# A change to a kernel

A Trainium2 kernel in Tile for eight cores. Each change is traced through the code before it is run; then its result is given, and at the end why.

## The inputs

From the reference program:

~~~python
D_MODEL = 1024
BATCH = 1
SEQ = 1024
DEPTH = 2
GRID_W = 64
CTX_LEN = 256
EPS = 1e-6
DN_HEADS = 4
DN_DK = 128
DN_DV = 128
DN_CHUNK = 64
DN_CONV_W = 3
QK_W = DN_HEADS * DN_DK
V_W = DN_HEADS * DN_DV
QKV_W = 2 * QK_W + V_W
POOL_WINDOWS = (2, 4, 8, 16)
POOL_GROUP = D_MODEL // 8
POOL_WIDTH = len(POOL_WINDOWS) * POOL_GROUP
MIX_WIDTH = V_W + POOL_WIDTH
EVEN_IN = QKV_W + V_W + 4 * DN_HEADS + POOL_WIDTH
SC_CONV_W = 3
N_EXPERTS = 16
D_EXPERT = D_MODEL // 2
EC_CAPACITY_FACTOR = 2
N_EVEN = (DEPTH + 1) // 2
N_ODD = DEPTH // 2
kernel_name = "hybrid_dit_deltanet_pool_shortconv_ecmoe"
_drawn_inputs = setup_float32
def setup_float32(seed: int = 0) -> dict:
    key = jax.random.key(0)
    ks = jax.random.split(key, 24)
    f32 = jnp.float32
    D = D_MODEL
    nrm = lambda k, shape, s: jax.random.normal(k, shape, f32) * s
    dt = jnp.exp(jax.random.uniform(ks[10], (N_EVEN, 2, DN_HEADS), f32, math.log(1e-3), math.log(1e-1)))
    return {
        "x": nrm(ks[0], (BATCH, SEQ, D), 1.0),
        "c": nrm(ks[1], (BATCH, D), 1.0),
        "ctx": nrm(ks[2], (BATCH, CTX_LEN, D), 1.0),
        "c_ctx": nrm(ks[3], (D,), 1.0),
        "ada_w": nrm(ks[4], (DEPTH, D, 6 * D), 0.5 * D ** -0.5),
        "ada_b": nrm(ks[5], (DEPTH, 6 * D), 0.02),
        "norm_mix": 1.0 + nrm(ks[6], (DEPTH, D), 0.02),
        "norm_ffn": 1.0 + nrm(ks[7], (DEPTH, D), 0.02),
        "norm_final": 1.0 + nrm(ks[8], (D,), 0.02),
        "ev_w_in": nrm(ks[9], (N_EVEN, D, EVEN_IN), D ** -0.5),
        "dn_conv": nrm(ks[11], (N_EVEN, DN_CONV_W, QKV_W), DN_CONV_W ** -0.5),
        "dn_a_log": jnp.log(jax.random.uniform(ks[12], (N_EVEN, 2, DN_HEADS), f32, 1.0, 16.0)),
        "dn_dt_bias": dt + jnp.log(-jnp.expm1(-dt)),
        "dn_norm": 1.0 + nrm(ks[13], (N_EVEN, DN_DV), 0.02),
        "pool_w": nrm(ks[14], (N_EVEN, len(POOL_WINDOWS), POOL_GROUP, POOL_GROUP), POOL_GROUP ** -0.5),
        "pool_scale": 1.0 + nrm(ks[15], (N_EVEN, POOL_WIDTH), 0.1),
        "ev_w_out": nrm(ks[16], (N_EVEN, MIX_WIDTH, D), MIX_WIDTH ** -0.5),
        "sc_w_in": nrm(ks[17], (N_ODD, D, 3 * D), D ** -0.5),
        "sc_conv": nrm(ks[18], (N_ODD, SC_CONV_W, D), SC_CONV_W ** -0.5),
        "sc_w_out": nrm(ks[19], (N_ODD, D, D), D ** -0.5),
        "router": nrm(ks[20], (DEPTH, D, N_EXPERTS), D ** -0.5),
        "w_gate": nrm(ks[21], (DEPTH, N_EXPERTS, D, D_EXPERT), D ** -0.5),
        "w_up": nrm(ks[22], (DEPTH, N_EXPERTS, D, D_EXPERT), D ** -0.5),
        "w_down": nrm(ks[23], (DEPTH, N_EXPERTS, D_EXPERT, D), D_EXPERT ** -0.5),
    }
def setup_float32(seed=0):
    import zlib
    import numpy as np
    out = dict(_drawn_inputs(seed))
    spreads = {}
    factors = {'ctx': 6.469,
     'c_ctx': 8.0,
     'norm_mix': 3.894,
     'norm_ffn': 6.113,
     'norm_final': 3.005,
     'dn_norm': 8.0}
    for name, (base, spread) in spreads.items():
        noise = np.random.default_rng([zlib.crc32(name.encode()), seed]).standard_normal(out[name].shape)
        drawn = base * np.exp(spread * noise) if base else spread * noise
        out[name] = __import__('jax').numpy.asarray(drawn.astype(out[name].dtype))
    for name, factor in factors.items():
        out[name] = (out[name] * factor).astype(out[name].dtype)
    return out
def setup_inputs():
    return {k: jnp.asarray(v).astype(jnp.bfloat16) for k, v in setup_float32(0).items()}
~~~

## The kernel

This version passes the check below. Parts that the changes do not touch are left out, as marked.

~~~python
from contextlib import ExitStack
import numpy as np
import concourse.bass as bass
from concourse import mybir
from concourse.libnrt import PhysicalAddress, get_dma_mask_from_physical, logical_to_physical_core_id
F32 = mybir.dt.float32
BF = mybir.dt.bfloat16
F16 = mybir.dt.float16
AF = mybir.ActivationFunctionType
ALU = mybir.AluOpType
AX = mybir.AxisListType
RG = [list(range(8))]
EPS = 1e-6
C8 = ("core_a", "core_b", "hbm")
def input_shard_spec():
    return {
        "ada_w": (None, C8, None),
        "c": (None, C8),
        "c_ctx": (C8,),
        "dn_a_log": (None, "hbm", ("core_a", "core_b")),
        "dn_dt_bias": (None, "hbm", ("core_a", "core_b")),
        "w_gate": (None, C8, None, None),
        "w_up": (None, C8, None, None),
        "w_down": (None, C8, None, None),
    }
def dbg(tc, name, ap):
    pass
# ... lines 28 to 42 left out
        lo = np.clip(t - w // 2, 0, 64)
        hi = np.clip(t + w - w // 2, 0, 64)
# ... lines 45 to 53 left out
def kernel(tc, ins, outs):
    import ml_dtypes
    nc = tc.nc
    V, S, G, T, Y = nc.vector, nc.scalar, nc.gpsimd, nc.tensor, nc.sync
# ... lines 58 to 65 left out
    hd = pid // 2
# ... lines 67 to 69 left out
    def gather(dst, src, pat, kind="repeat"):
        with tc.collective(replica_groups=RG, shared_outs=[dst], sems=1) as cc:
            inc = cc.remote_dma_broadcast_einops(dst, src, remote_sem=cc.sems[0], **{kind: pat})
            cc.wait_inc(cc.sems[0], inc, acquire=[dst])
    def after(a, b):
        tc.add_manual_dep(a.ins, b.ins.name, mybir.DependencyInfo(mybir.DependencyClass.NoSync, mybir.DependencyReason.DATA), reason="order")
    es = ExitStack()
    pp = es.enter_context(tc.sbuf_pool(name="pp", bufs=1))
    psp = es.enter_context(tc.psum_pool(name="ps", bufs=8))
    def ps(dt=F32, n=512):
        return psp.tile([128, n], dt, name="ps", tag="ps")
# ... lines 81 to 87 left out
    cc2 = pp.tile([128, 2], BF, name="cc2")
    Y.dma_start(out=cc2[:, 0:1], in_=ins["c"][0:1, :].rearrange("o p -> p o"))
    Y.dma_start(out=cc2[:, 1:2], in_=ins["c_ctx"][:].rearrange("(p o) -> p o", o=1))
    adaw = pj.tile([128, 6144], BF, name="adaw", tag="adaw")
    Y.dma_start(out=adaw[:, 0:2048], in_=ins["ada_w"][0, :, 0:2048])
    cst = pp.tile([128, 12 * 128], BF, name="cst")
    Y.dma_start(out=cst[:], in_=c_b16[:, :])
    rowsA = pp.tile([128, 128], BF, name="rowsA")
# ... lines 96 to 98 left out
    wq = pj.tile([128, 8, 386], BF, name="wq")
    wi = ins["ev_w_in"][0].rearrange("(k p) c -> p k c", p=128)
    wg16 = pj.tile([128, 8, 16], BF, name="wg16")
    Y.dma_start(out=wg16[:], in_=wi[:, :, 2048:2064])
    perm = pp.tile([128, 128], BF, name="perm")
# ... lines 104 to 106 left out
    def loadx(c):
        if c < 2:
            b = c + dr * (1 - 2 * c)
            src = ins["ctx"][0, bass.ds(b * 128, 128), :]
        else:
            b = (c - 2) + dr * (7 - 2 * (c - 2))
            src = ins["x"][0, bass.ds(b * 128, 128), :]
        xtc = pj.tile([128, 1024], BF, name="xt", tag="xt", bufs=6)
        xts[c] = xtc
        Y.dma_start(out=xtc[:], in_=src)
    for c in (2, 3):
        loadx(c)
    rowsB = pp.tile([38, 128], BF, name="rowsB")
# ... lines 120 to 123 left out
    onesb = pp.tile([128, 128], BF, name="onesb")
    V.memset(onesb[:], 1.0)
    ones16 = pp.tile([128, 128], F16, name="ones16")
    V.memset(ones16[:], 1.0)
    onesf = pp.tile([128, 128], F32, name="onesf")
    V.memset(onesf[:], 1.0)
    nhalf = pp.tile([128, 16], F32, name="nhalf")
    V.memset(nhalf[:], -0.5)
    epsc = pp.tile([128, 1], F32, name="epsc")
    V.memset(epsc[:], EPS)
    phalf = pp.tile([128, 16], F32, name="phalf")
    V.memset(phalf[:], 0.5)
    def rsq(dst, src, scale):
        n = src.shape[1]
        t = pp.tile([128, 16], F32, name="rsqt", tag="rsqt", bufs=4)
        V.tensor_scalar(t[:, 0:n], src, scale, EPS, op0=ALU.mult, op1=ALU.add)
        G.tensor_tensor(out=dst, in0=t[:, 0:n], in1=nhalf[:, 0:n], op=ALU.pow)
    adA = pp.tile([128, 16, 2], F32, name="adA")
    adAr = pp.tile([128, 8, 32], F32, name="adAr")
    colA = pp.tile([128, 128], F32, name="colA")
    colB = pp.tile([128, 38], F32, name="colB")
    colB16 = pp.tile([128, 33], F16, name="colB16")
    colBb = pp.tile([128, 33], BF, name="colBb")
    mdA = pp.tile([128, 16, 2], F32, name="mdA")
    mixT = mp.tile([128, 8, 128], F16, name="mixT")
    QH = mp.tile([128, 1280], F16, name="QH")
    KH = mp.tile([128, 1280], F16, name="KH")
    VH = mp.tile([128, 1280], F16, name="VH")
    rstdx = mp.tile([128, 10], F32, name="rstdx")
    gatec = mp.tile([128, 10, 2], F32, name="gatec")
    DU = mp.tile([128, 10, 128], F32, name="DU")
    qdE = mp.tile([128, 10, 128], F16, name="qdE")
    h16 = mp.tile([128, 8, 128], F16, name="h16")
    wx = pj.tile([128, 8, 386], F16, name="wx")
    wc = pj.tile([128, 8, 386], F16, name="wc", tag="wc")
    bh = pj.tile([128, 8, 4], BF, name="bh")
    xT = pj.tile([128, 8, 1280], BF, name="xT")
    ssx = pj.tile([128, 10], F32, name="ssx")
    rb = pj.tile([128, 1280], F32, name="rb", tag="rb")
    rsh = pj.tile([128, 2, 10], BF, name="rsh")
    up = cv.tile([128, 3, 1284], F16, name="up")
    dg = cv.tile([128, 9, 128], F16, name="dg")
    bcv = cv.tile([128, 3, 2], F32, name="bcv")
    scd = pp.tile([128, 24, 128], BF, name="scd")
    sm = lambda nm: mp.tile([128, 10], F32, name=nm)
    v3 = lambda p, n: p[:, 0:128 * n].rearrange("p (c t) -> p c t", t=128)
    groups = [(0, 256, wc, 1), (256, 512, wx, 259), (768, 512, wx, 771)]
    csh = pp.tile([128, 4], BF, name="csh")
    def ada_part(w, j0, j1, dst, nv):
        p = ps()
        for j in range(j0, j1):
            T.matmul(p[:, 4 * (j - j0):4 * (j - j0) + 4], lhsT=w[:, 128 * j:128 * j + 128], rhs=csh[:], start=True, stop=True)
        n = j1 - j0
        m1 = pp.tile([128, 48, 4], F32, name="adam", tag="adam", bufs=2)
        V.tensor_copy(m1[:, 0:n, :], p[:, 0:4 * n].rearrange("p (a b) -> p a b", b=4))
        V.tensor_add(dst, m1[:, 0:n, 0:nv], m1[:, 0:n, 2:2 + nv])
    def AB(sc, sh, nrm, nm):
        a = pp.tile([128, 8], F32, name=nm + "a")
        V.scalar_tensor_tensor(a[:], sc, 1.0, nrm, op0=ALU.add, op1=ALU.mult)
        return a, sh
    def xsq(c):
        jk = pj.tile([128, 1024], BF, name="jk", tag="jk", bufs=1)
        S.activation(jk[:], xts[c][:], AF.Square, accum_out=ssx[:, c:c + 1])
    def xtr(c):
        p = ps(BF, 1024)
        for k in range(8):
            T.transpose(p[:, 128 * k:128 * k + 128], xts[c][:, 128 * k:128 * k + 128], perm[:])
        V.tensor_copy(xT[:, :, 128 * c:128 * c + 128], p[:].rearrange("p (k t) -> p k t", k=8))
    def rstds(c0, n):
        sl = slice(c0, c0 + n)
        rsq(rstdx[:, sl], ssx[:, sl], 1.0 / 1024)
        V.tensor_copy(rsh[:, 0, sl], rstdx[:, sl])
        V.tensor_sub(rsh[:, 1, sl], rstdx[:, sl], rsh[:, 0, sl])
    def rbrow(c0, n):
        p = ps()
        for c in range(n):
            for v in range(2):
                T.matmul(p[:, 128 * c:128 * c + 128], lhsT=rsh[:, v, c0 + c:c0 + c + 1].broadcast_to([128, 128]), rhs=perm[:], start=(v == 0), stop=(v == 1))
        S.copy(rb[:, 128 * c0:128 * (c0 + n)], p[:, 0:128 * n])
    pend = []
    def evac():
        for a in pend:
            V.tensor_mul(*a)
        pend.clear()
    def project(g, bs, now=True):
        (t0, n, w, u0) = groups[g]
        for b in bs:
            p = ps()
            for k in range(8):
                T.matmul(p[:, 0:n], lhsT=w[:, k, off(b):off(b) + 128], rhs=xT[:, k, t0:t0 + n], start=(k == 0), stop=(k == 7))
            pend.append((up[:, b, u0:u0 + n], p[:, 0:n], rb[:, t0:t0 + n]))
            if now:
                evac()
    rowp = {}
    def decayA(c0, n):
        p = rowp[c0] = ps()
        for i in range(n):
            T.matmul(p[:, 128 * i:128 * i + 128], lhsT=ld[:, c0 + i:c0 + i + 1].broadcast_to([128, 128]), rhs=triuf[:], start=(i == 0), stop=(i == n - 1), skip_group_check=True)
        if c0:
            S.activation(qdE[:, c0:c0 + n, :], v3(p, n), AF.Exp)
    def decayB(c0, n):
        p = rowp[c0]
        T.matmul(v3(p, n), lhsT=identb, rhs=nmask.unsqueeze(1).broadcast_to([128, n, 128]), start=False, stop=True, skip_group_check=True)
        for i in range(n):
            c = c0 + i
            S.activation(DU[:, c, :], p[:, 128 * i:128 * i + 128], AF.Exp, bias=ngam[:, c:c + 1])
    ET = mybir.EngineType
    es_man = ExitStack()
    es_man.enter_context(tc.manual_schedule(engines={ET.PE, ET.Activation, ET.DVE}))
    ccf = pp.tile([128, 2], F32, name="ccf")
    V.tensor_scalar(ccf[:], cc2[:], -80.0, None, op0=ALU.max)
    cs = pp.tile([128, 2], F32, name="cs")
# ... lines 236 to 249 left out
    ab = pp.tile([128, 2], BF, name="ab")
    gl(G.dma_start(out=ab[:, 0:1], in_=ins["dn_a_log"][:, 0, :].partition_broadcast(128).rearrange("p a b -> p (a b)")))
    gl(G.dma_start(out=ab[:, 1:2], in_=ins["dn_dt_bias"][:, 0, :].partition_broadcast(128).rearrange("p a b -> p (a b)")))
    identf = pp.tile([128, 128], F32, name="identf")
    gl(G.tensor_copy(identf[:], identb))
    ident16 = pp.tile([128, 128], F16, name="ident16")
    gl(G.tensor_copy(ident16[:], identb))
    rev16 = pp.tile([128, 128], F16, name="rev16")
    gl(G.tensor_copy(rev16[:], cst[:, 384:512]))
    triuf = pp.tile([128, 128], F32, name="triuf")
    gl(G.tensor_copy(triuf[:], cst[:, 128:256]))
    permf = pp.tile([128, 128], F32, name="permf")
    gl(G.tensor_copy(permf[:], perm[:]))
    iorf = pp.tile([128, 128], F32, name="iorf")
    gl(G.iota(iorf[:], [[1, 128]], base=0, channel_multiplier=0, allow_small_or_imprecise_dtypes=True))
    tinyu = pp.tile([128, 128], F32, name="tinyu")
    gl(G.tensor_scalar(tinyu[:], striub, 1e-37, 1.0, op0=ALU.mult, op1=ALU.mult))
    iorow = pp.tile([128, 128], F16, name="iorow")
    gl(G.tensor_copy(iorow[:], iorf[:]))
    for b in (1, 0, 2):
        Y.dma_start(out=wq[:, :, off(b):off(b) + 128], in_=wi[:, :, bass.ds(hd * 128 + 512 * b, 128)])
        if b == 1:
            loadx(4)
# ... lines 273 to 275 left out
    for t in range(3):
        tap = t + dr * (2 - 2 * t)
        Y.dma_start(
            out=rowsB[3 * t:3 * t + 3, :],
            in_=ins["dn_conv"][0, bass.ds(tap, 1), :].rearrange("o (b c) -> (o b) c", b=3)[:, bass.ds(hd * 128, 128)],
        )
    for c in range(6, 10):
        loadx(c)
    xown = mp.tile([128, 1024], BF, name="xown")
    gl(Y.dma_start(out=xown[:], in_=ins["x"][0, bass.ds(pid * 128, 128), :]))
    plm = mp.tile([128, 4, 128], F16, name="plm")
    gl(Y.dma_start(out=plm[:], in_=c_pool[:, :].rearrange("p (g c) -> p g c", g=4)))
    pwb = mp.tile([128, 4, 128], BF, name="pwb")
    gl(Y.dma_start(out=pwb[:], in_=ins["pool_w"][0].rearrange("g c d -> c g d")))
    adaw1 = pj.tile([128, 6144], BF, name="adaw1")
    gl(Y.dma_start(out=adaw[:, 2048:6144], in_=ins["ada_w"][0, :, 2048:6144]))
    gl(Y.dma_start(out=adaw1[:], in_=ins["ada_w"][1]))
    wzp = mp.tile([128, 8, 1024], BF, name="wzp", tag="wzp")
# ... lines 294 to 305 left out
    V.tensor_reduce(mdA[:].rearrange("p a b -> p (a b)"), adAr[:].rearrange("p r f -> p f r"), axis=AX.X, op=ALU.add)
    V.tensor_add(mdA[:], mdA[:], colA[:, 0:16].unsqueeze(2).broadcast_to([128, 16, 2]))
    A1x, B1x = AB(mdA[:, 8:16, 0], mdA[:, 0:8, 0], colA[:, 96:104], "m1x")
    A1c, B1c = AB(mdA[:, 8:16, 1], mdA[:, 0:8, 1], colA[:, 96:104], "m1c")
# ... lines 310 to 329 left out
    sso = mp.tile([128, 1], F32, name="sso")
    jk = pj.tile([128, 1024], BF, name="jk", tag="jk", bufs=1)
# ... lines 332 to 340 left out
    rso = mp.tile([128, 1], F32, name="rso")
# ... lines 342 to 348 left out
    for v in range(4):
        for k in range(8):
            T.matmul(pg[:, 2 * v:2 * v + 2], lhsT=bh[:, k, v:v + 1].broadcast_to([128, 128]), rhs=wq[:, k, 384:386], start=(k == 0), stop=(k == 7))
    project(1, (2,))
    pB = ps(BF, 1024)
# ... lines 354 to 359 left out
    gb4 = pj.tile([128, 4, 2], F32, name="gb4")
    V.tensor_copy(gb4[:], pg[:, 0:8].rearrange("p (a b) -> p a b", b=2))
    gbi = pj.tile([128, 2, 2], F32, name="gbi")
    V.tensor_add(gbi[:], gb4[:, 0:2, :], gb4[:, 2:4, :])
    abf = mp.tile([128, 2], F32, name="abf")
    V.tensor_copy(abf[:], ab[:])
    V.tensor_add(gbi[:, :, 1:2], gbi[:, :, 1:2], abf[:, 1:2].unsqueeze(1).broadcast_to([128, 2, 1]))
    rsp = pj.tile([128, 10], F32, name="rsp")
    V.tensor_copy(rsp[:], prs[:, 0:10])
    V.tensor_mul(gatec[:], pgt[:, 0:20].rearrange("p (c g) -> p c g", g=2), rsp[:].unsqueeze(2).broadcast_to([128, 10, 2]))
    V.tensor_add(gatec[:, 0:2, :], gatec[:, 0:2, :], gbi[:, 1:2, :].broadcast_to([128, 2, 2]))
    V.tensor_add(gatec[:, 2:10, :], gatec[:, 2:10, :], gbi[:, 0:1, :].broadcast_to([128, 8, 2]))
    beta, ld, tA, tB = sm("beta"), sm("ld"), sm("tA"), sm("tB")
    V.tensor_scalar(beta[:], gatec[:, :, 0], -80.0, None, op0=ALU.max)
    V.tensor_scalar(tA[:], gatec[:, :, 1], -1.0, None, op0=ALU.mult)
    V.tensor_tensor(out=tB[:], in0=tA[:], in1=gatec[:, :, 1], op=ALU.min)
    ea = mp.tile([128, 1], F32, name="ea")
# ... lines 377 to 379 left out
    S.activation(tB[:], tB[:], AF.Ln, bias=1.0)
    V.tensor_tensor(out=dg[:], in0=ident16[:].unsqueeze(1).broadcast_to([128, 9, 128]), in1=colB16[:, 0:9].unsqueeze(2).broadcast_to([128, 9, 128]), op=ALU.mult)
    project(0, (1, 0, 2))
    rbrow(6, 4)
# ... lines 384 to 403 left out
    xn = mp.tile([128, 1024], F16, name="xn")
# ... lines 405 to 410 left out
    adB = pp.tile([128, 80], F32, name="adB")
    ada_part(adaw, 16, 48, adB[:, 0:32].unsqueeze(2), 1)
    ada_part(adaw1, 0, 48, adB[:, 32:80].unsqueeze(2), 1)
    adBr = mp.tile([128, 640], F32, name="adBr", tag="sz")
    adBv = adBr[:].rearrange("p (r f) -> p r f", r=8)
    gather(adBv, adB[:], "R p f -> S p R f")
    mdB = pp.tile([128, 80], F32, name="mdB")
    bs4 = pj.tile([128, 3, 4], F32, name="bs4")
    V.tensor_copy(bs4[:], pb[:, 0:12].rearrange("p (a b) -> p a b", b=4))
    bsum = pj.tile([128, 3, 2], F32, name="bsum")
    V.tensor_add(bsum[:], bs4[:, :, 0:2], bs4[:, :, 2:4])
    bneg = pj.tile([128, 3, 2], F32, name="bneg")
# ... lines 423 to 425 left out
    wsum = pj.tile([128, 3], F32, name="wsum")
    V.tensor_add(wsum[:], colB[:, 0:3], colB[:, 3:6])
    V.tensor_add(wsum[:], wsum[:], colB[:, 6:9])
    V.tensor_mul(bcv[:], bsum[:], wsum[:].unsqueeze(2).broadcast_to([128, 3, 2]))
    project(2, (0,))
    decayB(0, 2)
# ... lines 432 to 438 left out
    pss = psp.tile([128, 512], F32, name="pss", tag="ps")
    rqs, skb, rki = sm("rqs"), sm("skb"), sm("rki")
    def conv(b):
        H = (QH, KH, VH)[b]
        sqs = []
        for (t0, n, w, u0) in groups:
# ... lines 445 to 449 left out
            if b < 2:
                sq = cv.tile([128, 512], BF, name="sq", tag="sq", bufs=3)
                lsq.append(V.tensor_mul(sq[:, 0:n], H[:, t0:t0 + n], H[:, t0:t0 + n]))
                sqs.append((sq, t0, n))
        return sqs
    def sumsq(b, sqs):
        for (sq, t0, n) in sqs:
            for i in range(n // 128):
                c = 16 * (1 - b) + t0 // 128 + i
                T.matmul(pss[:, c:c + 1], lhsT=sq[:, 128 * i:128 * i + 128], rhs=onesb[:, 0:1], start=True, stop=True)
        ssb = sm(f"ss{b}")
        if b == 1:
            V.tensor_scalar(ssb[:], pss[:, 0:10], EPS, None, op0=ALU.add)
# ... lines 463 to 472 left out
    es_dl = ExitStack()
    dp = es_dl.enter_context(tc.sbuf_pool(name="dl", bufs=1, reuse_waits="tile"))
    wts = {}
    def load_expert(layer, nm, gate=None):
        src, sh = {"wut": ("w_up", [128, 2, 8, 512]), "wgt": ("w_gate", [128, 2, 8, 512]), "wdt": ("w_down", [128, 2, 4, 1024])}[nm]
        t = pe.tile(sh, BF, name=nm, tag=nm)
        for e in range(2):
            if gate is not None:
                V.tensor_copy(t[0:1, e, 0, 0:1], gate)
            Y.dma_start(out=t[:, e], in_=ins[src][layer, e].rearrange("(k p) f -> p k f", p=128))
        wts.setdefault(layer, {})[nm] = t
    rtb = []
    for layer in range(2):
        rt = pp.tile([128, 8, 16], BF, name="rt", tag="rt", bufs=2)
        Y.dma_start(out=rt[:], in_=ins["router"][layer].rearrange("(k p) e -> p k e", p=128))
        rtb.append(rt)
    for nm in ("wut", "wgt", "wdt"):
        load_expert(0, nm)
    big = lambda nm, dt=F16, n=128, tag=None: dp.tile([128, 10, n], dt, name=nm, tag=tag or nm)
    QS = ((0, 4), (4, 3), (7, 3))
    bc = lambda m, n=10: m.unsqueeze(1).broadcast_to([128, n, 128])
    sb = lambda m, c0, n: m[:, c0:c0 + n].unsqueeze(2).broadcast_to([128, n, 128])
    prp = []
    def hilo(col):
        hl = pp.tile([128, 2, 8], BF, name="hl", tag="hl", bufs=9)
        V.tensor_copy(hl[:, 0, :], col)
        V.tensor_sub(hl[:, 1, :], col, hl[:, 0, :])
        return hl
    def rowform(col, nm, hl=None, behind=None):
        r = prp[0].tile([128, 1024], F32, name="row" + nm, tag="row" + nm, bufs=1)
        if hl is None:
            hl = hilo(col)
        for q in range(2):
            p = ps()
            for k in range(4):
                for v in range(2):
                    op = T.matmul(p[:, 128 * k:128 * k + 128], lhsT=hl[:, v, 4 * q + k:4 * q + k + 1].broadcast_to([128, 128]), rhs=identb, start=(v == 0), stop=(v == 1))
                    if behind is not None:
                        after(op, behind)
            S.copy(r[:, 512 * q:512 * q + 512], p[:])
        return r
    def brow(hl, layer):
        pbr = ps()
        for k in range(8):
            for v in range(2):
                T.matmul(pbr[:, 0:16], lhsT=hl[:, v, k:k + 1].broadcast_to([128, 128]), rhs=rtb[layer][:, k, :], start=(k == 0 and v == 0), stop=(k == 7 and v == 1))
        BR = pp.tile([128, 16], F32, name=f"BR{layer}")
        V.tensor_copy(BR[:], pbr[:, 0:16])
        return BR
    l1r = {}
    def prep1():
        A2, B2 = AB(mdB[:, 64:72], mdB[:, 56:64], colA[:, 120:128], "m21")
        for nm, col in (("g1", mdB[:, 48:56]), ("A2", A2[:]), ("B2", B2), ("g2", mdB[:, 72:80])):
            l1r[nm + "hl"] = hilo(col)
    def row1(nm, behind=None):
        l1r[nm] = rowform(None, nm, l1r[nm + "hl"], behind)
    U = big("U")
    QK = big("QK")
    X = big("X")
    Yt = big("Yt")
    KV = big("KV", F16, 256)
    Kd = big("Kd")
    Pn = big("Pn")
    Ums = [None] + [big(f"Um{lv}") for lv in range(1, 7)]
    def prep(q):
        c0, n = QS[q]
        p = ps()
        for i in range(n):
            k_ = KH[:, 128 * (c0 + i):128 * (c0 + i) + 128]
            T.matmul(p[:, 128 * i:128 * i + 128], lhsT=k_, rhs=k_, start=True, stop=True)
        sl = slice(c0, c0 + n)
        for i in range(n):
            c = c0 + i
            V.scalar_tensor_tensor(U[:, c, :], p[:, 128 * i:128 * i + 128], skb[:, c:c + 1], DU[:, c, :], op0=ALU.mult, op1=ALU.mult)
        t1 = dp.tile([128, 4, 128], F16, name="t1", tag="t1", bufs=2)
        V.tensor_tensor(out=t1[:, 0:n, :], in0=U[:, sl, :], in1=bc(mU(0), n), op=ALU.mult)
        V.tensor_tensor(out=Yt[:, sl, :], in0=bc(ident16[:], n), in1=t1[:, 0:n, :], op=ALU.subtract)
        V.transpose(X[:, sl, :].rearrange("p c t -> p (c t)"), Yt[:, sl, :].rearrange("p c t -> p (c t)"))
        V.tensor_tensor(out=Ums[1][:, sl, :], in0=U[:, sl, :], in1=bc(mU(1), n), op=ALU.mult)
    def k_half(c0, n=5):
        p = ps(F16, 1024)
        for i in range(n):
            T.transpose(p[:, 128 * i:128 * i + 128], KH[:, 128 * (c0 + i):128 * (c0 + i) + 128], ident16[:])
        sl = slice(c0, c0 + n)
        V.tensor_tensor(out=KV[:, sl, 0:128], in0=v3(p, n), in1=sb(egc, c0, n), op=ALU.mult)
        return lambda: [S.mul(Kd[:, c0 + i, :], p[:, 128 * i:128 * i + 128], kdc[:, c0 + i:c0 + i + 1]) for i in range(n)]
    def v_half(c0, n=5):
        p = ps(F16, 1024)
        for i in range(n):
            T.transpose(p[:, 128 * i:128 * i + 128], VH[:, 128 * (c0 + i):128 * (c0 + i) + 128], ident16[:])
        for i in range(n):
            S.mul(KV[:, c0 + i, 128:256], p[:, 128 * i:128 * i + 128], rki[:, c0 + i:c0 + i + 1])
# ... lines 565 to 570 left out
    es_cv.close()
    prp.append(es.enter_context(tc.sbuf_pool(name="pr", bufs=1, side="right", reuse_waits="tile")))
    x1 = prp[0].tile([128, 1024], F32, name="x1")
    prep(1)
# ... lines 575 to 579 left out
    qd = qdE
    cdop = G.tensor_tensor(out=cdI[:], in0=bc(identf[:]), in1=sb(cdc, 0, 10), op=ALU.mult)
    qdop = G.tensor_tensor(out=qd[:, 2:10, :], in0=qdE[:, 2:10, :], in1=QH[:, 256:1280].rearrange("p (c t) -> p c t", t=128), op=ALU.mult)
    after(cdop, um[-1])
    after(qdop, um[-1])
    V.tensor_tensor(out=Ums[2][:], in0=U[:], in1=bc(mU(2)), op=ALU.mult)
# ... lines 586 to 588 left out
    v_half(5)
    pz, pl = ps(), ps()
    for q, p in ((0, pz), (1, pl)):
        for k in range(8):
            T.matmul(p[:], lhsT=h16[:, k, :], rhs=wzp[:, k, 512 * q:512 * q + 512], start=(k == 0), stop=(k == 7))
    wob = mp.tile([128, 8, 1024], BF, name="wob", tag="wzp")
    Y.dma_start(out=wob[:], in_=ins["ev_w_out"][0].rearrange("(k p) c -> p k c", p=128))
    for lv in range(1, 7):
        Um = Ums[lv]
        for qi, (c0, n) in enumerate(QS):
            p = ps()
            for i in range(n):
                T.matmul(p[:, 128 * i:128 * i + 128], lhsT=Um[:, c0 + i, :], rhs=X[:, c0 + i, :], start=True, stop=True)
            S.mul(Pn[:, c0:c0 + n, :], v3(p, n), -1.0)
        for qi, (c0, n) in enumerate(QS):
            sl = slice(c0, c0 + n)
            if lv < 6:
                p3 = ps()
# ... lines 607 to 611 left out
                if onact:
                    S.copy(X[:, sl, :], v3(p3, n))
                else:
                    V.tensor_tensor(out=X[:, sl, :], in0=X[:, sl, :], in1=v3(p3, n), op=ALU.add)
            p2 = ps()
            for i in range(n):
                T.matmul(p2[:, 128 * i:128 * i + 128], lhsT=Pn[:, c0 + i, :], rhs=Yt[:, c0 + i, :], start=True, stop=True)
            V.tensor_tensor(out=Yt[:, sl, :], in0=Yt[:, sl, :], in1=v3(p2, n), op=ALU.add)
        if lv == 3:
            for (c0, n) in ((2, 4), (6, 4)):
# ... lines 622 to 626 left out
        if lv == 1:
            sz = mp.tile([128, 640], F32, name="sz", tag="sz")
            S.activation(sz[:, 0:512], pz[:], AF.Silu)
            plr = pj.tile([128, 512], F16, name="plr")
            S.copy(plr[:], pl[:])
            kd = k_half(0)
        if lv == 2:
            kd()
            kd = k_half(5)
        if lv == 3:
# ... lines 637 to 640 left out
            gmr = pj.tile([128, 512], F16, name="gmr")
# ... lines 642 to 648 left out
    WU = big("WU", F16, 256)
    MT = big("MT")
    RT = big("RT")
    osend = dp.tile([128, 8, 128], F16, name="osend")
    St = big("St")
    def wu_mm(g):
        p = ps()
        for i in range(2):
            T.matmul(p[:, 256 * i:256 * i + 256], lhsT=Yt[:, 2 * g + i, :], rhs=KV[:, 2 * g + i, :], start=True, stop=True)
        return p
    def mt_mm(g):
        c0 = 2 * g
        p2 = ps()
        for i in range(2):
            c = c0 + i
            T.matmul(p2[:, 128 * i:128 * i + 128], lhsT=WU[:, c, 0:128], rhs=Kd[:, c, :], start=True, stop=True)
            if g > 0:
                T.matmul(p2[:, 256 + 128 * i:256 + 128 * i + 128], lhsT=WU[:, c, 0:128], rhs=QK[:, c, :], start=True, stop=True)
        V.tensor_tensor(out=MT[:, c0:c0 + 2, :], in0=cdI[:, c0:c0 + 2, :], in1=v3(p2, 2), op=ALU.subtract)
        return p2
    def rt_op(g, p2):
        c0 = 2 * g
        V.tensor_tensor(out=RT[:, c0:c0 + 2, :], in0=qd[:, c0:c0 + 2, :], in1=p2[:, 256:512].rearrange("p (c t) -> p c t", t=128), op=ALU.subtract)
    def scale(g, p):
        for i in range(2):
            S.mul(WU[:, 2 * g + i, :], p[:, 256 * i:256 * i + 256], skb[:, 2 * g + i:2 * g + i + 1])
    def step(c):
        p = ps()
        T.matmul(p[:, 0:128], lhsT=Kd[:, c, :], rhs=WU[:, c, 128:256], start=True, stop=(c == 0))
        if c > 0:
            T.matmul(p[:, 0:128], lhsT=MT[:, c, :], rhs=St[:, c, :], start=False, stop=True)
        return V.tensor_copy(St[:, c + 1, :], p[:, 0:128])
    def outp(c):
        p = ps()
        T.matmul(p[:, 0:128], lhsT=QK[:, c, :], rhs=WU[:, c, 128:256], start=True, stop=False)
        T.matmul(p[:, 0:128], lhsT=RT[:, c, :], rhs=St[:, c, :], start=False, stop=True)
        cc_ = c - 2
        S.mul(osend[:, bass.ds(cc_ + dr_s * (7 - 2 * cc_), 1), :].rearrange("p a b -> p (a b)"), p[:, 0:128], rqs[:, c:c + 1])
# ... lines 687 to 692 left out
            scale(g + 1, pw[g + 1])
        p2 = mt_mm(g)
        if g:
            step(2 * g - 2)
            if g > 1:
                outp(2 * g - 2)
            rt_op(g, p2)
            step(2 * g - 1)
            if g > 1:
                outp(2 * g - 1)
    lastst = step(8)
    outp(8)
    outp(9)
    orecv = dp.tile([128, 8, 128], F16, name="orecv")
    gather(orecv[:], osend[:], "R p S f -> S p R f", kind="rearrange")
    def head(hd, xres, A2r, q):
        if not hd:
            hd += [prp[0].tile([128, 1024], F32, name="tt", tag="tt", bufs=1), pp.tile([128, 2], F32, name="ssm", tag="ssm", bufs=2), []]
        tt, ss, tps = hd
        sl = slice(512 * q, 512 * q + 512)
        V.tensor_mul(tt[:, sl], xres[:, sl], A2r[:, sl])
        pj_ = ps()
        S.activation(pj_[:], xres[:, sl], AF.Square, accum_out=ss[:, q:q + 1])
    hd0, hd1 = [], []
    l0r = {}
    A2_, B2_ = AB(mdB[:, 16:24], mdB[:, 8:16], colA[:, 112:120], "m20")
    for nm, col in (("g1", mdB[:, 0:8]), ("A2", A2_[:]), ("B2", B2_), ("g2", mdB[:, 24:32])):
        l0r[nm] = hilo(col)
    prep1()
    scdop = V.tensor_tensor(out=scd[:], in0=identb.unsqueeze(1).broadcast_to([128, 24, 128]), in1=colBb[:, 9:33].unsqueeze(2).broadcast_to([128, 24, 128]), op=ALU.mult)
    pq2 = [ps(), ps()]
    for q in range(2):
        for k in range(4, 8):
            T.matmul(pq2[q][:], lhsT=mixT[:, k, :], rhs=wob[:, k, 512 * q:512 * q + 512], start=(k == 4), stop=False, skip_group_check=True)
    g1r = rowform(None, "g1", l0r["g1"])
    orv = orecv[:].rearrange("p (h d) f -> p h d f", d=2)
    p = ps()
    pv = p[:].rearrange("p (h f) -> p h f", h=4)
    T.matmul(pv, lhsT=ident16[:], rhs=orv[:, :, 0, :], start=True, stop=False)
    T.matmul(pv, lhsT=rev16[:], rhs=orv[:, :, 1, :], start=False, stop=True)
    osq = dp.tile([128, 512], F32, name="osq")
    S.activation(osq[:], p[:], AF.Square)
    ss4 = dp.tile([128, 4], F32, name="ss4")
    V.tensor_reduce(ss4[:], osq[:].rearrange("p (h f) -> p h f", h=4), axis=AX.X, op=ALU.add)
    rs4 = dp.tile([128, 4], F32, name="rs4")
    rsq(rs4[:], ss4[:], 1.0 / 128)
    rows0 = [rowform(None, nm, l0r[nm]) for nm in ("A2", "B2")] + [None, brow(l0r["B2"], 0)]
    on = dp.tile([128, 512], F16, name="on")
    for h in range(4):
        V.scalar_tensor_tensor(on[:, 128 * h:128 * h + 128], p[:, 128 * h:128 * h + 128], rs4[:, h:h + 1], sz[:, 128 * h:128 * h + 128], op0=ALU.mult, op1=ALU.mult)
    p = ps(F16, 1024)
    for h in range(4):
        T.transpose(p[:, 128 * h:128 * h + 128], on[:, 128 * h:128 * h + 128], ident16[:])
    V.tensor_scalar(mixT[:, 0:4, :], p[:, 0:512].rearrange("p (h f) -> p h f", h=4), colB[:, 37:38], None, op0=ALU.mult)
    for q in range(2):
        p = pq2[q]
        for k in range(4):
            T.matmul(p[:], lhsT=mixT[:, k, :], rhs=wob[:, k, 512 * q:512 * q + 512], start=False, stop=(k == 3), skip_group_check=True)
        sl = slice(512 * q, 512 * q + 512)
        V.tensor_mul(x1[:, sl], p[:], g1r[:, sl])
        V.tensor_add(x1[:, sl], x1[:, sl], xown[:, sl])
        head(hd0, x1, rows0[0], q)
    es_man.close()
    es_dl.close()
    es_pb.close()
    es_mix.close()
    dbg(tc, "x1", x1[:])
    lp = es.enter_context(tc.sbuf_pool(name="l1", bufs=1, reuse_waits="tile"))
    swi = lp.tile([128, 8, 3072], BF, name="swi")
    def moe(layer, rows, xres, hd, hook1, hookB, hook3, final=None):
        A2r, B2r, _, BR = rows
        wgt, wut, wdt = (wts[layer][nm] for nm in ("wgt", "wut", "wdt"))
        with tc.sbuf_pool(name=f"moe{layer}", bufs=1, reuse_waits="tile") as qp:
            es_m = ExitStack()
            es_m.enter_context(tc.manual_schedule(engines={ET.PE, ET.Activation, ET.DVE}))
            tt, ss, tps = hd
            rs = qp.tile([128, 1], F32, name="rs")
            hi = qp.tile([128, 8, 128], BF, name="hi", tag="xg", bufs=2)
            lo = qp.tile([128, 8, 128], BF, name="lo", tag="xg", bufs=2)
            pl = ps()
            for q in range(2):
                p = ps()
                for k in range(4):
                    T.transpose(p[:, 128 * k:128 * k + 128], tt[:, 512 * q + 128 * k:512 * q + 128 * k + 128], identf[:])
                tps.append(p)
            for q in range(2):
                pq = tps[q][:].rearrange("p (k t) -> p k t", k=4)
                S.copy(hi[:, 4 * q:4 * q + 4, :], pq)
                if q == 1:
                    V.tensor_add(rs[:], ss[:, 0:1], ss[:, 1:2])
                    rsq(rs[:], rs[:], 1.0 / 1024)
                V.tensor_tensor(out=lo[:, 4 * q:4 * q + 4, :], in0=pq, in1=hi[:, 4 * q:4 * q + 4, :], op=ALU.subtract)
                for v, h in enumerate((hi, lo)):
                    for k in range(4 * q, 4 * q + 4):
                        T.matmul(pl[:, 0:16], lhsT=h[:, k, :], rhs=rtb[layer][:, k, :], start=(q == 0 and v == 0 and k == 0), stop=(q == 1 and v == 1 and k == 7))
            lg = qp.tile([128, 16], F32, name="lg")
            V.scalar_tensor_tensor(lg[:], pl[:, 0:16], rs[:], BR[:], op0=ALU.mult, op1=ALU.add)
            mx = qp.tile([128, 1], F32, name="mx")
            V.tensor_reduce(mx[:], lg[:], axis=AX.X, op=ALU.max, negate=True)
            aff = qp.tile([128, 16], F32, name="aff")
            sme = qp.tile([128, 1], F32, name="sme")
            S.activation(aff[:], lg[:], AF.Exp, bias=mx[:], scale=1.0, accum_out=sme[:])
            V.reciprocal(sme[:], sme[:])
            V.tensor_scalar(aff[:], aff[:], sme[:], None, op0=ALU.mult)
            ac = qp.tile([128, 8, 2], F32, name="ac")
            gather(ac[:], aff[:].rearrange("p (s e) -> p s e", e=2), "R p S f -> S p R f", kind="rearrange")
            h2b = qp.tile([128, 1024], F16, name="h2b", tag="xg", bufs=2)
            V.scalar_tensor_tensor(h2b[:], tt[:], rs[:], B2r[:], op0=ALU.mult, op1=ALU.add)
            h2a = qp.tile([128, 8, 1024], F16, name="h2a", tag="h2a")
            gather(h2a[:], h2b[:], "R p f -> S p R f")
            hookB(0)
            Sg = qp.tile([128, 8, 2, 128], BF, name="Sg")
            ars, dgs = [], []
            for e in range(2):
                ar = qp.tile([128, 1024], F32, name="ar", tag="ar", bufs=2)
                for q in range(2):
                    p = ps()
                    for b in range(4):
                        T.matmul(p[:, 128 * b:128 * b + 128], lhsT=ac[:, 4 * q + b, e:e + 1].broadcast_to([128, 128]), rhs=identf[:], start=True, stop=True)
                    S.copy(ar[:, 512 * q:512 * q + 512], p[:])
                ars.append(ar)
            def diag(e):
                d = prp[0].tile([128, 8, 128], F32, name="d", tag="tt", bufs=1)
                arv = ars[e][:].rearrange("p (b t) -> p b t", b=8)
                for h in (slice(0, 4), slice(4, 8)):
                    G.tensor_tensor(out=d[:, h, :], in0=arv[:, h, :], in1=ac[:, h, e:e + 1].broadcast_to([128, 4, 128]), op=ALU.subtract)
                    G.tensor_tensor(out=d[:, h, :], in0=d[:, h, :], in1=tinyu[:].unsqueeze(1).broadcast_to([128, 4, 128]), op=ALU.subtract)
                dgs.append(d)
            def compare(e, C, b, lo_=0, hi_=1024):
                ar, sc, m = ars[e], ac[:, b, e:e + 1], 128 * (b + 1)
                m = max(m, lo_)
                if m < hi_:
                    V.tensor_scalar(C[:, b, m:hi_], ar[:, m:hi_], sc, None, op0=ALU.is_le)
                if hi_ < 1024:
                    return
                if b > NR:
                    V.tensor_scalar(C[:, b, 128 * NR:128 * b], ar[:, 128 * NR:128 * b], sc, None, op0=ALU.is_lt)
            def later(e, C, b, kr):
                jk = qp.tile([128, 1024], BF, name="jk", tag="ys", bufs=2)
                m = 128 * (b + 1)
                S.activation(jk[:, m:1024], C[:, b, m:1024], AF.Copy, scale=-1.0, bias=1.0, accum_out=kr[:, b:b + 1])
            def count(pr, C, b):
                for i in range(b + 1 if b < NR else NR, 8):
                    if i != b:
                        T.matmul(pr[:, i:i + 1], lhsT=C[:, b, 128 * i:128 * i + 128], rhs=onesb[:, 0:1], start=(b == 0 and i == 1), stop=False, skip_group_check=True)
            def dsel(e, D, h):
                V.tensor_scalar(D[:, 4 * h:4 * h + 4, :], dgs[e][:, 4 * h:4 * h + 4, :], 0.0, None, op0=ALU.is_lt)
            def select(e, pr, kr, D):
                if e == 1:
                    for h in range(2):
                        dsel(e, D, h)
                else:
                    diag(1)
                for i in range(8):
                    T.matmul(pr[:, i:i + 1], lhsT=D[:, i, :], rhs=onesb[:, 0:1], start=False, stop=(i == 7), skip_group_check=True)
                rk = qp.tile([128, 8], F16, name="rk", tag="rk", bufs=2)
                V.tensor_add(rk[:], pr[:, 0:8], kr[:])
                for h in range(2):
                    V.tensor_tensor(out=Sg[:, 4 * h:4 * h + 4, e, :], in0=iorow[:].unsqueeze(1).broadcast_to([128, 4, 128]), in1=rk[:, 4 * h:4 * h + 4].unsqueeze(2).broadcast_to([128, 4, 128]), op=ALU.is_equal)
            def fetch(e):
                xg = qp.tile([128, 8, 128], F16, name="xg", tag="xg", bufs=2)
                for q in range(2):
                    p = ps()
                    for k in range(4 * q, 4 * q + 4):
                        for b in range(8):
                            T.matmul(p[:, 128 * (k - 4 * q):128 * (k - 4 * q) + 128], lhsT=h2a[:, b, 128 * k:128 * k + 128], rhs=Sg[:, b, e, :], start=(b == 0), stop=(b == 7))
                    (V.tensor_copy if q and e else S.copy)(xg[:, 4 * q:4 * q + 4, :], p[:].rearrange("p (k t) -> p k t", k=4))
                return xg
            def hidden(e, xg, mid=None):
                pG, pU = ps(), ps()
# ... lines 863 to 865 left out
                sg = qp.tile([128, 512], F32, name="sg", tag="sg", bufs=1)
# ... lines 867 to 872 left out
                hid = qp.tile([128, 512], BF, name="hid", tag="hid", bufs=2)
                V.tensor_mul(hid[:], sg[:], pU[:])
                return hid
            def send(cc, i, dst, src, pat, kind="repeat"):
                inc = cc.remote_dma_broadcast_einops(dst, src, remote_sem=cc.sems[i], **{kind: pat})
                cc.wait_inc(cc.sems[i], inc, acquire=[dst])
            def down(e, hid):
                ys = qp.tile([128, 2, 512], BF, name="ys", tag="ys", bufs=2)
                ya = yal[e]
                for q in range(2):
                    p = ps()
                    for f in range(4):
                        T.matmul(p[:], lhsT=hid[:, 128 * f:128 * f + 128], rhs=wdt[:, e, f, 512 * q:512 * q + 512], start=(f == 0), stop=(f == 3))
                    V.scalar_tensor_tensor(ys[:, q, :], p[:], gt[:, e:e + 1], rows[2][:, 512 * q:512 * q + 512], op0=ALU.mult, op1=ALU.mult)
                    send(cc, 2 * e + q, ya[:, q], ys[:, q, :], "R p f -> S p R f")
            NR = 3
            krs = []
            for e in range(2):
                kr = qp.tile([128, 8], F32, name="kr", tag="kr", bufs=2)
# ... lines 892 to 894 left out
            C = qp.tile([128, 8, 1024], BF, name="C", tag="big")
            pr = ps()
            D = qp.tile([128, 8, 128], BF, name="D", tag="Eq", bufs=1)
# ... lines 898 to 908 left out
            ahl = qp.tile([128, 8, 2, 2], BF, name="ahl")
            V.tensor_copy(ahl[:, :, :, 0], ac[:])
            V.tensor_sub(ahl[:, :, :, 1], ac[:], ahl[:, :, :, 0])
            C = qp.tile([128, 8, 1024], BF, name="C", tag="big")
# ... lines 913 to 920 left out
            SgA = qp.tile([128, 16, 128], BF, name="SgA")
            STa = qp.tile([128, 8, 2, 128], BF, name="STa")
            def second():
                D = qp.tile([128, 8, 128], BF, name="D", tag="Eq", bufs=1)
                select(1, pr, krs[1], D)
                gather(SgA[:].rearrange("p (r e) t -> p r (e t)", e=2), Sg[:].rearrange("p b e t -> p b (e t)"), "R p S f -> S p R f", kind="rearrange")
# ... lines 927 to 933 left out
            g4 = qp.tile([128, 2, 2], F32, name="g4")
            V.tensor_copy(g4[:], pgt[:, 0:4].rearrange("p (a b) -> p a b", b=2))
            gt = qp.tile([128, 2], F32, name="gt")
            V.tensor_add(gt[:], g4[:, :, 0], g4[:, :, 1])
            yal = [qp.tile([128, 2, 8, 512], BF, name="ya", tag=("h2a", "big")[e]) for e in range(2)]
# ... lines 939 to 949 left out
            for e in range(2):
                for q in range(2):
                    for r in range(8):
                        T.matmul(pc[q][:], lhsT=STa[:, r, e, :], rhs=yal[e][:, q, r, :], start=(e == 0 and r == 0), stop=(e == 1 and r == 7), skip_group_check=True)
            es_t = ExitStack()
            es_t.enter_context(tc.manual_schedule(engines={ET.PE, ET.Activation, ET.DVE}))
            ssn = pp.tile([128, 3], F32, name="ssn", tag="ssn", bufs=2)
            if final:
                xg_ = prp[0].tile([128, 1024], F32, name="xg_", tag="tt", bufs=1)
            for i, (a, n) in enumerate(((0, 512), (512, 256), (768, 256))):
                sl = slice(a, a + n)
                xop = V.tensor_add(xres[:, sl], xres[:, sl], pc[a // 512][:, a % 512:a % 512 + n])
                pj_ = ps()
                S.activation(pj_[:, 0:n], xres[:, sl], AF.Square, accum_out=ssn[:, i:i + 1])
                if final and i == 0:
                    V.tensor_mul(xg_[:, sl], xres[:, sl], nfr[:, sl])
            rsn = pp.tile([128, 1], F32, name="rsn", tag="rsn", bufs=2)
            V.tensor_reduce(rsn[:], ssn[:], axis=AX.X, op=ALU.add)
            rsq(rsn[:], rsn[:], 1.0 / 1024)
            if final:
                V.tensor_mul(xg_[:, 512:1024], xres[:, 512:1024], nfr[:, 512:1024])
            es_t.close()
            return (xop, rsn, xg_) if final else (xop, rsn)
    def load_swi(js, gate, cp):
        for j in js:
            cp(swi[0:1, 0, 1024 * j:1024 * j + 1], gate)
        for j in js:
            Y.dma_start(out=swi[:, :, 1024 * j:1024 * j + 1024], in_=ins["sc_w_in"][0].rearrange("(k p) c -> p k c", p=128)[:, :, 1024 * j:1024 * j + 1024])
    def hookB_0(b):
        rows0[2] = rowform(None, "g2", l0r["g2"])
        row1("g1")
        l1r["BR"] = brow(l1r["B2hl"], 1)
    xop0, rs0 = moe(0, rows0, x1, hd0, lambda h2a: load_swi((1, 2), h2a[0:1, 7, 0:1], S.copy), hookB_0, lambda g: load_swi((0,), g[0:1, 15, 0:1], S.copy))
    g1r = l1r["g1"]
    A1, B1 = AB(mdB[:, 40:48], mdB[:, 32:40], colA[:, 104:112], "m11")
    with tc.sbuf_pool(name="scm", bufs=1, reuse_waits="tile") as qp:
        swo = qp.tile([128, 8, 1024], BF, name="swo")
        V.tensor_copy(swo[0:1, 0, 0:1], x1[0:1, 1023:1024])
        Y.dma_start(out=swo[:], in_=ins["sc_w_out"][0].rearrange("(k p) c -> p k c", p=128))
        load_expert(1, "wut", x1[0:1, 0:1])
        jk = qp.tile([128, 1024], F32, name="jk")
        xn = qp.tile([128, 1024], F16, name="xn")
        for q in range(2):
            V.tensor_scalar(xn[:, 512 * q:512 * q + 512], x1[:, 512 * q:512 * q + 512], rs0[:], None, op0=ALU.mult)
        row1("A2", xop0)
        row1("g2", xop0)
        row1("B2", xop0)
        p = [ps(F16, 1024), ps(F16, 1024)]
        ACTK = (1, 3, 6)
        for k in range(8):
            T.transpose(p[k in ACTK][:, 128 * k:128 * k + 128], xn[:, 128 * k:128 * k + 128], ident16[:])
        hT = qp.tile([128, 8, 128], F16, name="hT")
# ... lines 1002 to 1006 left out
        pad = qp.tile([128, 8, 130], BF, name="pad")
        gcs = qp.tile([128, 8, 128], F32, name="gcs")
        def proj(j, q):
            p = ps()
            for i in range(4):
                m = 1024 * j + 128 * (4 * q + i)
                for k in range(8):
                    T.matmul(p[:, 128 * i:128 * i + 128], lhsT=swi[:, k, m:m + 128], rhs=hT[:, k, :], start=(k == 0), stop=(k == 7))
            return p
        for q in range(2):
            pc = proj(1, q)
# ... lines 1018 to 1020 left out
        edge = qp.tile([128, 2, 8], BF, name="edge")
        V.tensor_copy(edge[:, 0, :], pad[:, :, 1])
        V.tensor_copy(edge[:, 1, :], pad[:, :, 128])
        eall = qp.tile([128, 8, 16], BF, name="eall")
# ... lines 1025 to 1027 left out
        epad = qp.tile([128, 10, 16], BF, name="epad")
# ... lines 1029 to 1032 left out
        uT = qp.tile([128, 8, 128], BF, name="uT")
        gb2 = []
        for q in range(2):
            pb = proj(0, q)
            gbs = qp.tile([128, 4, 128], F32, name="gbs", tag="gbs", bufs=2)
            S.copy(gbs[:], v3(pb, 4))
            gb2.append(gbs)
        for q in range(2):
            gbs = gb2[q]
            pcv = ps()
            for i in range(4):
                k = 4 * q + i
                for t in range(3):
                    T.matmul(pcv[:, 128 * i:128 * i + 128], lhsT=scd[:, 8 * t + k, :], rhs=pad[:, k, t:t + 128], start=(t == 0), stop=(t == 2))
            V.tensor_mul(uT[:, 4 * q:4 * q + 4, :], gbs[:], v3(pcv, 4))
        for q in range(2):
            p = ps()
            for k in range(8):
                T.matmul(p[:], lhsT=uT[:, k, :], rhs=swo[:, k, 512 * q:512 * q + 512], start=(k == 0), stop=(k == 7))
            sl = slice(512 * q, 512 * q + 512)
            V.tensor_mul(jk[:, sl], p[:], g1r[:, sl])
            V.tensor_add(x1[:, sl], x1[:, sl], jk[:, sl])
            head(hd1, x1, l1r["A2"], q)
    dbg(tc, "x3", x1[:])
    rows1 = tuple(l1r[n] for n in ("A2", "B2", "g2", "BR"))
    nfr = prp[0].tile([128, 1024], BF, name="nfr", tag="rowg1", bufs=1)
    Y.dma_start(out=nfr[:], in_=ins["norm_final"][:].partition_broadcast(128))
    def warm(b):
        p = ps()
        for i in range(6):
            T.matmul(p[:], lhsT=identb, rhs=cst[:, 512:1024], start=True, stop=True)
    _, rs, xg_ = moe(1, rows1, x1, hd1, lambda h: None, warm, lambda g: None, final=nfr)
    oa = pe.tile([128, 8, 1024], BF, name="oa", tag="wut")
    G.memset(oa[:], 0.0)
    with tc.sbuf_pool(name="fin", bufs=1) as qp:
        ob = qp.tile([128, 4, 256], BF, name="ob")
        for q in range(4):
            if q % 2:
# ... lines 1071 to 1074 left out
        with tc.collective(replica_groups=RG, shared_outs=[oa[:]], sems=4) as cc:
            for arm in tc.SwitchCoreId([ET.Pool], n=512):
                rank = arm.logical % 8
                chip = arm.logical - rank
                def route(src):
                    ps_, pd = (logical_to_physical_core_id(chip + k, arm.node_id_4, trn_type="TRN2") for k in (src, 0))
                    return get_dma_mask_from_physical(ps_, pd), PhysicalAddress.from_phys(pd)
                total = 1 + sum(bin(route(k)[0]).count("1") for k in range(1, 8))
                mask, pa = route(rank)
# ... lines 1084 to 1098 left out
~~~

## The check

Each version is built for the chip and then run in the instruction-level simulator with its race detector on. The run must end, and the outputs must be finite and agree with the reference within bounds. A version can fail by a data race, a semaphore race, a deadlock, NaN or inf, wrong values, a read of memory that it has not written, or a refusal by the build. The simulator fills memory that was never written with NaN and refuses most reads of bytes that still belong to an earlier tile. Tile gives a tile its slot at its first write; tiles of one tag take their slots in the order in which the code first writes them, while other ready work may be reordered; a deadlock over slots is found when the kernel is built.

## Change 1, to the kernel above

~~~diff
--- before.py
+++ after.py
@@ -522,6 +522,7 @@
     l1r = {}
     def prep1():
         A2, B2 = AB(mdB[:, 64:72], mdB[:, 56:64], colA[:, 120:128], "m21")
+        l1r["a2"] = A2
         for nm, col in (("g1", mdB[:, 48:56]), ("A2", A2[:]), ("B2", B2), ("g2", mdB[:, 72:80])):
             l1r[nm + "hl"] = hilo(col)
     def row1(nm, behind=None):
@@ -705,12 +706,18 @@
     outp(9)
     orecv = dp.tile([128, 8, 128], F16, name="orecv")
     gather(orecv[:], osend[:], "R p S f -> S p R f", kind="rearrange")
-    def head(hd, xres, A2r, q):
+    def scaled_router(layer, a2):
+        f = prp[0].tile([128, 8, 16], F32, name="rtf", tag="rtf", bufs=1)
+        hl = prp[0].tile([128, 2, 8, 16], BF, name="rth", tag="rth", bufs=2)
+        V.tensor_tensor(out=f[:], in0=rtb[layer][:], in1=a2.unsqueeze(2).broadcast_to([128, 8, 16]), op=ALU.mult)
+        V.tensor_copy(hl[:, 0], f[:])
+        V.tensor_tensor(out=hl[:, 1], in0=f[:], in1=hl[:, 0], op=ALU.subtract)
+        return hl
+    def head(hd, xres, q):
         if not hd:
-            hd += [prp[0].tile([128, 1024], F32, name="tt", tag="tt", bufs=1), pp.tile([128, 2], F32, name="ssm", tag="ssm", bufs=2), []]
-        tt, ss, tps = hd
+            hd += [pp.tile([128, 2], F32, name="ssm", tag="ssm", bufs=2), []]
+        ss, tps = hd
         sl = slice(512 * q, 512 * q + 512)
-        V.tensor_mul(tt[:, sl], xres[:, sl], A2r[:, sl])
         pj_ = ps()
         S.activation(pj_[:], xres[:, sl], AF.Square, accum_out=ss[:, q:q + 1])
     hd0, hd1 = [], []
@@ -719,6 +726,7 @@
     for nm, col in (("g1", mdB[:, 0:8]), ("A2", A2_[:]), ("B2", B2_), ("g2", mdB[:, 24:32])):
         l0r[nm] = hilo(col)
     prep1()
+    rth = [scaled_router(0, A2_[:]), scaled_router(1, l1r["a2"][:])]
     scdop = V.tensor_tensor(out=scd[:], in0=identb.unsqueeze(1).broadcast_to([128, 24, 128]), in1=colBb[:, 9:33].unsqueeze(2).broadcast_to([128, 24, 128]), op=ALU.mult)
     pq2 = [ps(), ps()]
     for q in range(2):
@@ -751,7 +759,7 @@
         sl = slice(512 * q, 512 * q + 512)
         V.tensor_mul(x1[:, sl], p[:], g1r[:, sl])
         V.tensor_add(x1[:, sl], x1[:, sl], xown[:, sl])
-        head(hd0, x1, rows0[0], q)
+        head(hd0, x1, q)
     es_man.close()
     es_dl.close()
     es_pb.close()
@@ -765,7 +773,8 @@
         with tc.sbuf_pool(name=f"moe{layer}", bufs=1, reuse_waits="tile") as qp:
             es_m = ExitStack()
             es_m.enter_context(tc.manual_schedule(engines={ET.PE, ET.Activation, ET.DVE}))
-            tt, ss, tps = hd
+            ss, tps = hd
+            tt = prp[0].tile([128, 1024], F32, name="tt", tag="tt", bufs=1)
             rs = qp.tile([128, 1], F32, name="rs")
             hi = qp.tile([128, 8, 128], BF, name="hi", tag="xg", bufs=2)
             lo = qp.tile([128, 8, 128], BF, name="lo", tag="xg", bufs=2)
@@ -773,8 +782,9 @@
             for q in range(2):
                 p = ps()
                 for k in range(4):
-                    T.transpose(p[:, 128 * k:128 * k + 128], tt[:, 512 * q + 128 * k:512 * q + 128 * k + 128], identf[:])
+                    T.transpose(p[:, 128 * k:128 * k + 128], xres[:, 512 * q + 128 * k:512 * q + 128 * k + 128], identf[:])
                 tps.append(p)
+            V.tensor_mul(tt[:, 0:512], xres[:, 0:512], A2r[:, 0:512])
             for q in range(2):
                 pq = tps[q][:].rearrange("p (k t) -> p k t", k=4)
                 S.copy(hi[:, 4 * q:4 * q + 4, :], pq)
@@ -782,9 +792,11 @@
                     V.tensor_add(rs[:], ss[:, 0:1], ss[:, 1:2])
                     rsq(rs[:], rs[:], 1.0 / 1024)
                 V.tensor_tensor(out=lo[:, 4 * q:4 * q + 4, :], in0=pq, in1=hi[:, 4 * q:4 * q + 4, :], op=ALU.subtract)
-                for v, h in enumerate((hi, lo)):
+                if q == 1:
+                    V.tensor_mul(tt[:, 512:1024], xres[:, 512:1024], A2r[:, 512:1024])
+                for v, (h, w) in enumerate(((hi, 0), (hi, 1), (lo, 0))):
                     for k in range(4 * q, 4 * q + 4):
-                        T.matmul(pl[:, 0:16], lhsT=h[:, k, :], rhs=rtb[layer][:, k, :], start=(q == 0 and v == 0 and k == 0), stop=(q == 1 and v == 1 and k == 7))
+                        T.matmul(pl[:, 0:16], lhsT=h[:, k, :], rhs=rth[layer][:, w, k, :], start=(q == 0 and v == 0 and k == 0), stop=(q == 1 and v == 2 and k == 7))
             lg = qp.tile([128, 16], F32, name="lg")
             V.scalar_tensor_tensor(lg[:], pl[:, 0:16], rs[:], BR[:], op0=ALU.mult, op1=ALU.add)
             mx = qp.tile([128, 1], F32, name="mx")
@@ -1052,7 +1064,7 @@
             sl = slice(512 * q, 512 * q + 512)
             V.tensor_mul(jk[:, sl], p[:], g1r[:, sl])
             V.tensor_add(x1[:, sl], x1[:, sl], jk[:, sl])
-            head(hd1, x1, l1r["A2"], q)
+            head(hd1, x1, q)
     dbg(tc, "x3", x1[:])
     rows1 = tuple(l1r[n] for n in ("A2", "B2", "g2", "BR"))
     nfr = prp[0].tile([128, 1024], BF, name="nfr", tag="rowg1", bufs=1)
~~~

### Trace

1. The hunks in order.
 - `prep1` adds `l1r["a2"] = A2`, a handle to the pp tile `m21a`.
 - `scaled_router` is new: prp[0] tiles `rtf` (F32 [128,8,16], bufs=1) and `rth` (BF [128,2,8,16], bufs=2), with three DVE operations per layer.
 - `head` loses `tt`, its multiply and the argument `A2r`; `hd` becomes `[ssm, []]`.
 - `rth = [...]` is called twice after `prep1()`.
 - Both calls of `head` drop an argument.
 - `moe` unpacks `ss, tps = hd` and takes `tt` (prp[0], tag `tt`) itself.
 - The transposes read `xres`; `tt` is written in two halves, before and inside the loop over q.
 - The logit loop runs three passes into PSUM tile `pl`, with `rth` as rhs.

2. Names. `AB` returns the tile `a`, so `l1r["a2"][:]` is [128,8]. The key "a2" differs from "A2", which `row1("A2", xop0)` fills later. `rows0` still has four entries for `A2r, B2r, _, BR = rows`. `rth` is assigned before `moe(0, ...)`, and nothing printed in `moe` rebinds it. The new loop name `w` is read by no printed nested function. All names resolve.

3. Is the first read of each operand of `scaled_router` preceded by a write? `rtb[layer]` is filled by `Y.dma_start(out=rt[:], ...)`, issued before the experts' loads. `A2_` and `A2` are written by `scalar_tensor_tensor` in `AB`, on DVE ahead of the new calls. `a2.unsqueeze(2).broadcast_to([128, 8, 16])` has a step of 0 on the last dimension, the form already used for `dg`. Both inputs are SBUF tensors from partition 0, and the output is SBUF, so the VectorE operands are legal. Tile adds the semaphores, including those between consecutive DVE operations.

4. Slots of the new tags. Layer 0's `f` is written, then read by the copy to `hl[:, 0]` and by the subtract. Layer 1's `f` needs the single `rtf` slot; its last reader is that subtract, earlier on DVE, so no cycle forms. Two `rth` tiles fill two slots. The tag never turns over.

5. Algebra. Formerly the logits were rs·Σ(x·A2)·router + BR; now they are rs·Σx·(A2·router) + BR. Router rows load as `(k p) e -> p k e`, so d = 128k+p. `rowform` puts column k, partition n, at 128k+n, which is the same d. The transposes put x's chunk k on partitions likewise. `h[:, k, :]` against `rth[layer][:, w, k, :]` pairs matching d.

6. Precision. The terms are hi·whi, hi·wlo and lo·whi; lo·wlo, about 2^-18 relative, is omitted. The hi/lo representation already left about 2^-18, both in the transposed tensor and in the A2 row. The three residues remain of that order, so a large departure in routing is not indicated.

7. Accumulation in `pl`. The start is q=0, v=0, k=0, which is (hi,0) and the first instruction. For q=0 the passes are (hi,0), (hi,1), (lo,0) over k=0..3, twelve matmuls. For q=1 they cover k=4..7, ending at v=2, k=7, where stop is set. All write `pl[:, 0:16]`, and no other group opens in that bank. The Trainium skill's PSUM page makes a second `first_mm` in one bank and quadrant harmful while a group is open there; only one occurs here. Operands are BF by BF. The group holds.

8. Tag `tt`. The order of first writes becomes tt(0), d, d, tt(1), d, d, xg_. Does tt(1) wait on something later? The slot's prior owner is layer 0's second `d`, read by `dsel` in `select(1, ...)`, inside `moe(0)`. It finishes before the layer ends. `h2b` reads all of `tt`; the halves are written at `tt[:, 0:512]` before the loop and `tt[:, 512:1024]` at q=1, both ahead of it on DVE. No byte is unwritten.

9. `A2r` now lives longer. Layer 0's `rowA2` is last read in `moe(0)`; the next writer of that tag is `row1("A2", xop0)`, after it. In layer 1 no printed tile takes `rowA2` after that. `x1` is read by the transposes and the multiplies at the start, and written by `xop` at the tail. The order is a tracked WAR.

10. Engine neighbours. On DVE, `tt[:, 0:512]` precedes lo(0), and the second half follows lo(1). Neither input depends on PE. PE's transposes wait only for `x1` and `identf`. Tag `xg` keeps hi, lo, h2b: h2b needs hi's slot, released by the (hi,1) matmuls before `lg`. PSUM tile order is unchanged.

11. Space during `moe`, when pp, prp, pe, lp and moe are all open. The growth is 512 + 2·512 = 1536 bytes per partition. Sums by pool:
 - pe: wut, wgt, wdt = 3·16384 = 49152.
 - lp: swi = 8·3072·2 = 49152.
 - prp: x1 4096, four rows 16384, tt 4096 = 24576; afterwards 26112.
 - moe, large tags: xg 4096, h2a 16384, Sg 4096, ar 8192, big 16384, ys 4096, Eq 2048, SgA 4096, STa 4096, sg 2048, hid 2048 = 67584; small tiles 388; total 67972.
 - pp, printed tiles: scd 6144, cst 3072, adam 1536, adAr 1024, the eight constants from identf to iorow 3328, the rest 5040; total 20144.

12. Before the change: 49152 + 49152 + 24576 + 67972 + 20144 = 210996. After: 212532. The Trainium skill's SBUF page gives 224 KiB less 16 KiB scratch, about 208 KiB = 212992 bytes. The margin was 1996 and is now 460, without rounding.

13. Rounding each tile to 32 bytes per partition adds, in pp: cc2 28, epsc 28, colB 8, colB16 30, colBb 30, csh 24, ccf 24, cs 24, ab 4→32 28, ssm 48, ssn 40, rsn 56, which is 368. In moe: rs, mx and sme 84, rk 32, g4 16, gt 24, which is 156. With 524 more the former version needs 211520, which fits with 1472 left. The new one needs 213056, which is 64 over. The gap of 1472 is smaller than the growth of 1536. Parts of moe and of the pp declarations are left out and could only add tiles; the upper limit is given only as approximate.

14. Is any counted tile closed by then? `es_dl`, `es_pb` and `es_mix` close before `lp` opens, and none of their tiles is in the sum. `prp` is entered on `es`, which stays open. swi opens before `moe(0)` and serves the short-convolution stage after it. pe's tiles are used in both layers, and `oa` later takes tag `wut`. The five pools do coexist.

15. Weighing. Arithmetic, order, slots and PSUM accumulation hold. The one finding is the space: the printed tiles, rounded, exceed 208 KiB by a few dozen bytes after the change, where they fitted before. It would be met first, at the build. The doubt lies in the exact limit. The forecast is that the build refuses the kernel for lack of SBUF, with a pass nearly as likely.

Verdict before the run: the build refuses it (chance of passing: 47 in 100).

### Result

The version was refused by the build.

~~~text
ValueError: Not enough space for pool "moe0" with 66.53125 kb per partition, max_allocated=0 in MemoryType.SB. There was 66.3125 kb per partition left
Pool allocated at kernel.py:844
~~~

## Trying a fix

Step 13 found this fault. Pool `moe0` asks 66.53125 kb against 66.3125 left, so 224 bytes are missing; `rtf` and `rth` added 1536 to `prp`. `rtf` is only scratch, so its 512 bytes can share `t1`'s slots in `dp`, closed before `moe0`.

~~~diff
--- before.py
+++ after.py
@@ -708,5 +708,5 @@
     gather(orecv[:], osend[:], "R p S f -> S p R f", kind="rearrange")
     def scaled_router(layer, a2):
-        f = prp[0].tile([128, 8, 16], F32, name="rtf", tag="rtf", bufs=1)
+        f = dp.tile([128, 8, 16], F32, name="rtf", tag="t1", bufs=2)
         hl = prp[0].tile([128, 2, 8, 16], BF, name="rth", tag="rth", bufs=2)
         V.tensor_tensor(out=f[:], in0=rtb[layer][:], in1=a2.unsqueeze(2).broadcast_to([128, 8, 16]), op=ALU.mult)
~~~

`prp` shrinks by 512 bytes, so `moe0` fits with 288 to spare, and `moe1` has the same large tiles. A `t1` slot holds 1024 bytes, so `dp` does not grow. The earlier `t1` tiles are read by DVE in `prep`, ahead of `scaled_router`, so no wait closes a cycle. What remains is a fault after allocation that the refusal hid, chiefly the values from the regrouped logits; a pass is likely. Chance of passing: 83 in 100.

The patched version passed the check.

The patched version passed, not run on a chip. The run confirms that returning 512 bytes lets `moe0` fit and that `t1`'s slots can hold `f`; it does not test the single `rtf` slot. The patch cures the fault and keeps the whole change; each `f` now waits for the last reader of an earlier tile in its `t1` slot; the printed readers, in `prep`, are already ahead on DVE. Giving `f` the tag `tt` in `prp` is another place to mend, untested.

## Why change 1 failed

The rule is one of space: pools that are open together must fit in a partition side by side, and a tag counts at full size for as long as its pool is open, whether or not its tile is still in use. Before the change 1312 bytes were spare during `moe0`, and that margin alone protected these lines. Nothing in the `moe` pool or `prp` shrank in return: `tt` keeps its tag and size.

On a chip. The build refuses this version, so no program exists and nothing reaches a chip.

The trace in hindsight. The forecast was right, by the right cause. Steps 11 to 13 decided it: 67972 plus 156 of rounding is 68128, exactly the pool size in the message.

Step 13 is false in "1472 left" and "64 over": the message gives 1312 and 224. The gap of 160 bytes lies in tiles on left-out lines or in the true limit, which the step took as 208 KiB; the message does not say which.

Step 10 is false in "Neither input depends on PE": `x1` comes from `V.tensor_mul(x1[:, sl], p[:], g1r[:, sl])`, with `p` from matmuls, and the `A2` row from `rowform`'s matmuls. Its "wait only for `x1` and `identf`" also leaves out the `ps` slot, which each transposed PSUM tile must be given at its first write.

The doubt whether the space suffices is settled, while the exact limit stays open. The patched version's pass supports the arithmetic, the `tt` and `rth` slots and the `pl` accumulation.

To carry over. When a change adds tiles to a pool that stays open across a later large pool, add up all pools open together in bytes per partition, each tile rounded up to a multiple of 32, and compare the growth with the spare space. A scratch tile needed only briefly counts there for as long as its pool is open.
